# A change to a kernel

A Trainium2 kernel in raw Bass. Each change is traced through the code before it is run; then its result is given, and at the end why.

## The inputs

From the reference program:

~~~python
D_MODEL = 1024
BATCH = 1
SEQ = 512
DEPTH = 2
CHUNK = 64
HEAD_DIM = 64
N_HEADS_ATTN = 8
N_IDX_HEADS = 4
IDX_DIM = 64
TOPK_MAX = 256
Q_BLOCK = 64
N_HEADS_RET = 4
N_HEADS_MLSTM = 4
CONV_WIDTH = 4
ROPE_THETA = 10000.0
N_EXPERTS = 16
N_GROUPS = 4
EXPERTS_PER_GROUP = N_EXPERTS // N_GROUPS
TOP_K_EXPERTS = 2
D_FF_EXPERT = 256
LN_EPS = 1e-5
MIX_ATTN = N_HEADS_ATTN * HEAD_DIM
MIX_RET = N_HEADS_RET * HEAD_DIM
MIX_MLSTM = N_HEADS_MLSTM * HEAD_DIM
D_MIX = MIX_ATTN + MIX_RET + MIX_MLSTM
DEEPNORM_ALPHA = (2.0 * DEPTH) ** 0.25
DEEPNORM_BETA = (8.0 * DEPTH) ** -0.25
SPLIT_SIZES = (
    MIX_ATTN, MIX_ATTN, MIX_ATTN,
    N_IDX_HEADS * IDX_DIM, IDX_DIM, N_IDX_HEADS,
    MIX_RET, MIX_RET, MIX_RET, MIX_RET,
    MIX_MLSTM, MIX_MLSTM, MIX_MLSTM, MIX_MLSTM,
    N_HEADS_MLSTM, N_HEADS_MLSTM,
)
IN_PROJ_WIDTH = sum(SPLIT_SIZES)
SPLIT_OFFSETS = tuple(int(v) for v in np.cumsum((0,) + SPLIT_SIZES)[:-1])
SPLIT_POINTS = SPLIT_OFFSETS[1:]
B_CONV = 4
def setup_inputs(seed=0):
    out = dict(first_inputs(seed))
    for name, value in second_inputs(seed + 1).items():
        if name != "x":
            out[name + "_2"] = value
    return out
def setup_inputs(seed=0):
    import zlib
    import numpy as np
    out = dict(_drawn_inputs(seed))
    spreads = {}
    factors = {'i_bias': 48.627,
     'conv_b': 4.725,
     'rwkv_w1_2': 5.692,
     'rwkv_w2_2': 5.326,
     'rwkv_k_k_2': 3.105,
     'rwkv_ln_g_2': 3.053,
     'rwkv_ln_b_2': 6.87,
     'attn_q_g_2': 8.0,
     'attn_k_g_2': 8.0}
    for name, (base, spread) in spreads.items():
        noise = np.random.default_rng([zlib.crc32(name.encode()), seed]).standard_normal(out[name].shape)
        drawn = base * np.exp(spread * noise) if base else spread * noise
        out[name] = jnp.asarray(drawn.astype(out[name].dtype))
    for name, factor in factors.items():
        out[name] = (out[name] * factor).astype(out[name].dtype)
    return out
~~~

## The kernel

This version passes the check below. Parts that the changes do not touch are left out, as marked.

~~~python
from contextlib import ExitStack
import math
import numpy as np
import concourse.bass as bass
from concourse import mybir
from concourse.alu_op_type import AluOpType as ALU
F32 = mybir.dt.float32
F32R = mybir.dt.float32r
I32 = mybir.dt.int32
ACT = mybir.ActivationFunctionType
AX = mybir.AxisListType
P = 128
D = 1024
S = 512
DEPTH = 2
DC = D // P
ST = S // P
# ... lines 18 to 31 left out
    def __init__(self, nc, name):
        self.name = name
        self.sem = nc.alloc_semaphore(name)
        self.base = 0
        self.n = 0
    def up(self, k=1):
        self.n += k
        return self.sem
    def at(self, count):
        return self.base + count
class Core:
    def __init__(self, nc):
        self.nc = nc
        self.signals = {}
        self.blocks = []
        self.issued = 0
        self.used = 0
        self.stages = 0
        self.released = []
        self.l = 0
        self.preloads = []
        self.hold = 10 ** 6
    def sb(self, name, shape, dt=F32):
        return self.nc.alloc_sbuf_tensor(name, shape, dt)
    def sig(self, name):
        if name not in self.signals:
            self.signals[name] = Signal(self.nc, name)
        return self.signals[name]
# ... lines 60 to 95 left out
    pe.matmul(bank, w_hi, x_hi, start=first, stop=False)
    pe.matmul(bank, w_hi, x_lo, start=False, stop=False)
    return pe.matmul(bank, w_lo, x_hi, start=False, stop=last)
# ... lines 99 to 134 left out
    def __init__(self, K, x, gain, spare, columns=False):
        self.K, self.x, self.gain, self.spare, self.columns = K, x, gain, spare, columns
        self.squared, self.added, self.mean = K.sig("squared"), K.sig("squares_summed"), K.sig("mean_ready")
        self.root, self.ready = K.sig("deviation_ready"), K.sig("inverse_ready")
# ... lines 139 to 148 left out
        K = self.K
# ... lines 150 to 155 left out
        K = self.K
# ... lines 157 to 161 left out
        K = self.K
# ... lines 163 to 168 left out
def linear(K, name, x, nblk, kb=1, token_major=(), evac_v=None, evac_s=None, side=None, conv=None, tail_v=None,
           rms=None, beside=None, scalar_for=None, affine=None):
# ... lines 171 to 281 left out
        before = scalar_takes[:u + 1]
# ... lines 283 to 345 left out
    K.stage(name, tensor=pe_, vector=v_, scalar=s_, **({"gpsimd": g_} if ada or rms or beside else {}),
            **({"sync": beside.sync} if beside else {}))
def ada_part(K, v, w, i, done):
    step, summed = K.sig("v_step"), K.sig("ada_summed")
# ... lines 350 to 355 left out
        ins = v.scalar_tensor_tensor(out=part, in0=w[:, k, :], scalar=K.c_act[:, k:k + 1], in1=part, op0=ALU.mult, op1=ALU.add)
# ... lines 357 to 362 left out
        ins = pe.matmul(K.ps[:, 7, 2 * b + half:2 * b + half + 1], part, K.ones[:, 0:1], start=True, stop=True)
    ins.then_inc(summed.up(), 1)
class AdaBeside:
    def __init__(self, K, columns, nstep, rest0, rest1):
        self.K, self.columns = K, columns
        self.done, self.loaded = K.sig("ada_part_v"), [K.sig(f"ada_loaded_{i}") for i in range(2)]
        steps = nstep - (rest1 - rest0)
        self.until = [-(-len(columns) * min(n + 1, max(rest0, n + 1 - rest1 + rest0)) // steps) for n in range(nstep)]
        self.of_step = lambda n: range(self.until[n - 1] if n else 0, self.until[n])
        self.slot = lambda i: K.T2[:, (i % 2) * 8 * BC:(i % 2 + 1) * 8 * BC]
# ... lines 373 to 388 left out
    st = K.sig("v_step")
# ... lines 390 to 398 left out
def opening(K, a):
    st, summed, done = K.sig("v_step"), K.sig("ada_summed"), K.sig("ada_part_v")
    ld, ld_x, ld_w = K.sig("constants_loaded"), K.sig("tokens_loaded"), [K.sig(f"weights_loaded_{b}") for b in range(8)]
    sigmoid, act, turned, copied = K.sig("c_sigmoid"), K.sig("c_ready"), K.sig("turned"), K.sig("turned_out")
# ... lines 403 to 417 left out
    def pe_(pe):
# ... lines 419 to 425 left out
        def total(i, b):
# ... lines 427 to 452 left out
    def v_(v):
# ... lines 454 to 470 left out
        m, bias = K.mod[:, 0, 0:16], K.vec("b_ada", 0)[:, 0:16]
        v.wait_ge(tensor_done.sem, tensor_done.at(len(by_tensor)))
        v.wait_ge(summed.sem, summed.at(len(by_vector)))
        for bank, blocks in ((6, by_tensor), (7, by_vector)):
# ... lines 475 to 486 left out
class Angles:
    def __init__(self, K, a):
        self.K, self.a = K, a
        self.loaded, self.ready = K.sig("constants_loaded"), K.sig("angles_ready")
        self.pos, self.ang, self.turns, self.absolute = K.h(0), K.h(1), K.h(2), K.h(3)
    def sync(self, sp):
        K, a = self.K, self.a
        sp.dma_start(K.pos_i[:, :], bass.AP(tensor=a["positions"].tensor, offset=0, ap=[[0, P], [1, S]])).then_inc(
            self.loaded.up(16), 16)
        sp.dma_start(K.invf[:, :], a["k_invf"]).then_inc(self.loaded.up(16), 16)
    def pe(self, pe, n):
        pass
    def g(self, g):
        pass
    def v(self, v, n):
        K, st = self.K, self.K.sig("v_step")
        pos, ang, turns, absolute = self.pos, self.ang, self.turns, self.absolute
        def do(ins):
            ins.then_inc(st.up(), 1)
            v.wait_ge(st.sem, st.n)
# ... lines 507 to 525 left out
    def s(self, s, n):
        K = self.K
        if n == 6:
            s.wait_ge(self.ready.sem, self.ready.at(1))
            s.activation(K.sin[:, :], self.ang, ACT.Sin).then_inc(K.sig("s_step").up(), 1)
            s.activation(K.cos[:, :], self.absolute, ACT.Sin).then_inc(K.sig("s_step").up(), 1)
def feature_norm(K, name, src, n, mean_mat, eps, subtract, out, gain=None, bias=None, sq=None, whole=True, mult=1.0,
# ... lines 533 to 539 left out
    rows = ST * groups
    row = lambda c, t: t * groups + (0 if whole else c * halves)
    inverse = K.scr_q[0:rows, 0:P]
    spread_bank = lambda c: K.ps[:, 2 if whole else (2, 3, 5, 6)[c % 4], :]
    def pe_(pe):
# ... lines 545 to 563 left out
        for c in range(1 if whole else n):
            if c >= 4:
                pe.wait_ge(norm.sem, norm.at(c - 3))
            for t in range(ST):
                for i in range(halves):
                    r, width = row(c, t) + i, P // halves
                    one_hot = K.ident[0:rows, r:r + 1].to_broadcast([rows, width])
# ... lines 571 to 573 left out
    def v_(v):
        if subtract:
            for c in range(n):
                v.wait_ge(mean.sem, mean.at(1 if whole else c + 1))
                v.tensor_tensor(src(c), src(c), K.ps[:, 0 if whole else c % 2, :], ALU.subtract).then_inc(cent.up(), 1)
# ... lines 579 to 590 left out
        if modulate:
            out2, scale, shift = modulate
# ... lines 593 to 596 left out
    def s_(s):
        for c in range(n):
            if subtract:
# ... lines 600 to 604 left out
        s.activation(inverse, K.ps[0:rows, 4, 0:P], ACT.Sqrt, scale=mult, bias=K.eps(eps)[0:rows, :]).then_inc(sd.up(), 1)
        if bias is not None:
            for c in range(n):
# ... lines 608 to 634 stand in the diff
    ready, relu, used = K.sig("index_product"), K.sig("index_relu"), K.sig("index_summed")
    st, dl = K.sig("v_step"), K.sig("decay_loaded")
    sc, wt, pv, oe = K.sig("score_product"), K.sig("weighted"), K.sig("head_product"), K.sig("head_copied")
    swapped, copied, step = K.sig("swapped"), K.sig("swapped_copied"), K.sig("g_step")
# ... lines 639 to 643 left out
    rotated = lambda i: step.at(3 * (i + 1))
# ... lines 645 to 647 left out
    def pe_(pe):
# ... lines 649 to 655 left out
        def swap(i):
            if i >= 2:
                pe.wait_ge(copied.sem, copied.at(i - 1))
            pe.matmul(K.ps[:, 2 + i % 2, :], K.swap[:, :], turn[i], start=True, stop=True).then_inc(swapped.up(), 1)
# ... lines 660 to 691 left out
    def g_(g):
        for i, c in enumerate(turn):
            g.wait_ge(copied.sem, copied.at(i + 1))
            g.tensor_tensor(c, c, K.cos[:, :], ALU.mult).then_inc(step.up(), 1)
            g.tensor_tensor(other(i), other(i), K.sin[:, :], ALU.mult).then_inc(step.up(), 1)
# ... lines 697 to 728 left out
    def v_(v):
# ... lines 730 to 743 left out
        for t in range(ST):
            w = (t + 1) * P
            work, top = K.work[:, 0:w], K.top8[:, :]
# ... lines 747 to 758 left out
            bias = K.mask_bias(t)
# ... lines 760 to 782 left out
def softmax_attention(K, name, heads, q, k, v_raw, v_parts, scale, bias, out, tiles, k_hi, more_p, bias_source=None):
    sc, ma, ex, no = K.sig("score_product"), K.sig("masked"), K.sig("exponentials"), K.sig("normalised")
    tr, ph, pl_, pv, oe = (K.sig(n) for n in ("probs_turned", "probs_hi", "probs_lo", "head_product", "head_summed"))
    st, rs, qh, ql = K.sig("v_step"), K.sig("row_sums"), K.sig("operands_hi"), K.sig("operands_lo")
    vh, vl, mo = K.sig("values_hi"), K.sig("values_lo"), K.sig("values_moved")
# ... lines 788 to 795 left out
    turned = lambda n, w: K.ps[:, (2, 3, 7)[n % 3], 0:w]
    bank = lambda n: K.ps[:, (0, 1, 6)[n % 3], :]
    col = lambda n, i: K.cols[:, 4 * (n % 4) + i:4 * (n % 4) + i + 1]
    rows = lambda h: slice(64 * (h % 2), 64 * (h % 2) + 64)
# ... lines 800 to 869 left out
    def v_(v):
# ... lines 871 to 891 left out
        def probs_lo(n):
# ... lines 893 to 896 left out
            v.tensor_tensor(pt(h, 1)[:, blocks, t * P:w], turned(n, w).rearrange("p (b q) -> p b q", q=P),
                            pt(h, 0)[:, blocks, t * P:w].bitcast(F32), ALU.subtract).then_inc(pl_.up(), 1)
        def head_sum(h):
            v.wait_ge(mo.sem, mo.at(h + 1))
            v.tensor_tensor(out(h), K.ps[rows(h), 4 + h % 2, :], K.scr_q[rows(h), :], ALU.add).then_inc(oe.up(), 1)
# ... lines 902 to 917 left out
    def s_(s):
        def operands_hi(h):
# ... lines 920 to 923 left out
            s.copy(q_part(h, 0)[rows(h), :], q(h)).then_inc(qh.up(), 1)
        def move(h):
# ... lines 926 to 928 left out
            s.copy(K.scr_q[rows(h), :], K.ps[others(h), 4 + h % 2, :]).then_inc(mo.up(), 1)
        def exponentials(n):
            w = (items[n][1] + 1) * P
            s.wait_ge(ma.sem, ma.at(n + 1))
            if n >= 5:
                s.wait_ge(tr.sem, tr.at(n - 4))
            s.activation(p(n)[:, 0:w], a(n)[:, 0:w], ACT.Exp, bias=col(n, 1), scale=-1.0, accum_out=col(n, 2)).then_inc(ex.up(), 1)
        def probs_hi(n):
            h, t = items[n]
            w = (t + 1) * P
            s.wait_ge(tr.sem, tr.at(n + 1))
            s.copy(pt(h, 0)[:, 0:t + 1, t * P:w], turned(n, w).rearrange("p (b q) -> p b q", q=P)).then_inc(ph.up(), 1)
# ... lines 941 to 954 left out
    K.stage(name, sync=sync_, tensor=pe_, vector=v_, scalar=s_, gpsimd=g_)
class MlstmParts:
    def __init__(self, K, vt):
        big, self.rows = K.big, lambda h: slice(64 * (h % 2), 64 * (h % 2) + 64)
        self.others = lambda h: slice(64 - 64 * (h % 2), 128 - 64 * (h % 2))
        self.k = lambda h, lo: K.t1r[:, (4 * lo + h) * S:(4 * lo + h + 1) * S]
        self.k_raw = lambda h: big(18 + h // 2)[self.rows(h), :]
        self.q_raw = lambda c: big(16 + c)
        self.q = lambda c, lo: K.bigr[:, (16 + c) * S:(17 + c) * S] if lo else K.scr_r[:, (14 + c) * S:(15 + c) * S]
        values = K.hr[:, 0:4 * S].rearrange("p (t h i d) -> p t h i d", t=ST, h=4, i=2)
# ... lines 965 to 979 stand in the diff
    inverse = K.scr_q[0:n_rows, 0:P]
    def pe_(pe):
        for c in range(2):
            pe.matmul(K.ps[:, c, :], K.bd[:, :], y(c), start=True, stop=True).then_inc(mean.up(), 1)
        for c in range(2):
            pe.wait_ge(sqr.sem, sqr.at(c + 1))
            for t in range(ST):
                at = P - row(c, t)
# ... lines 988 to 997 stand in the diff
                for i in range(2):
                    r = row(c, t) + i
# ... lines 1000 to 1038 stand in the diff
            v.tensor_tensor(y(c), y(c), K.ps[:, 2 + c, :], ALU.mult).then_inc(st.up(), 1)
    def g_(g):
        lo = K.sig("operands_lo")
        for c in range(2):
            g.wait_ge(oh.sem, oh.at(c + 1))
            g.tensor_tensor(parts.q(c, 1), parts.q_raw(c), parts.q(c, 0).bitcast(F32), ALU.subtract).then_inc(lo.up(), 1)
        for c in range(2):
            g.wait_ge(sqr.sem, sqr.at(c + 1))
            g.tensor_tensor(y(c), y(c), silu(c), ALU.mult).then_inc(gated.up(), 1)
        for t in range(ST):
            g.wait_ge(vh.sem, vh.at(t + 1))
            g.tensor_tensor(parts.values(t, 1), parts.v_raw(t), parts.values(t, 0).bitcast(F32), ALU.subtract).then_inc(lo.up(), 1)
        g.wait_ge(lo.sem, lo.n)
        g.wait_ge(gated.sem, gated.at(2))
        for h in range(4):
            g.wait_ge(oh.sem, oh.at(2 + h + 1))
# ... lines 1055 to 1065 stand in the diff
        for c in range(2):
            s.copy(parts.q(c, 0), parts.q_raw(c)).then_inc(oh.up(), 1)
        s.wait_ge(summed.sem, summed.at(1))
        s.activation(inverse, K.ps[0:n_rows, 4, 0:P], ACT.Sqrt, bias=K.eps(LN_EPS)[0:n_rows, :]).then_inc(sd.up(), 1)
        for t in range(ST):
# ... lines 1071 to 1079 stand in the diff
    N = len(items)
    sc, wt, no = K.sig("score_product"), K.sig("weighted"), K.sig("decays_ready")
    wh, wl = K.sig("operands_hi"), K.sig("operands_lo")
    pv, oe, st, bc, mo = (K.sig(n) for n in ("head_product", "head_summed", "v_step", "rows_spread", "values_moved"))
    nm, dg, su = K.sig("rows_copied"), K.sig("diagonal_ready"), K.sig("weights_summed")
    de, rc, sp = K.sig("row_sums"), K.sig("inverse_ready"), K.sig("inverse_spread")
    E = lambda n: K.scr[:, (5 + n % 2) * S:(6 + n % 2) * S]
    A = lambda n: K.scr[:, (7, 8, 10, 11)[n % 4] * S:(8, 9, 11, 12)[n % 4] * S]
    total = lambda h: K.scr[:, (h % 2) * S:(h % 2 + 1) * S]
    sums, inverse = (lambda h: K.ps[:, 4, 4 * (h % 2):4 * (h % 2) + 4]), K.cols[:, 0:ST]
    A_hi, A_lo = (lambda n: K.hr[:, (4 + n % 2) * S:(5 + n % 2) * S]), (lambda n: K.hr[:, (6 + n % 2) * S:(7 + n % 2) * S])
    negM = lambda h: (K.work[:, :], K.scr[:, 9 * S:10 * S])[h % 2]
    dgb = lambda n: (K.scr_p[:, :], K.scr_p2[:, :])[n % 2]
    rows, others = parts.rows, parts.others
    bank = lambda n: K.ps[:, n % 2, :]
    def pe_(pe):
# ... lines 1096 to 1103 stand in the diff
                pe.wait_ge(wt.sem, wt.at(n - 1))
            k_hi, k_lo = (parts.k(h, i)[:, t * P:(t + 1) * P] for i in range(2))
            q_hi, q_lo = (parts.q(h // 2, i)[:, t * P:S] for i in range(2))
# ... lines 1107 to 1110 left out
        def head(n):
            h, t = items[n]
            w, first, last = S - t * P, t == 0, t == ST - 1
# ... lines 1114 to 1119 left out
            pe.matmul(num, parts.v(h, t), A_lo(n)[:, 0:w], start=False, stop=last, skip_group_check=True).then_inc(pv.up(), 1)
# ... lines 1121 to 1145 left out
    def v_(v):
        def finish(h):
            r = rows(h)
            v.wait_ge(mo.sem, mo.at(h + 1))
# ... lines 1150 to 1153 left out
        def divisor(h):
# ... lines 1155 to 1157 left out
            v.tensor_tensor(inverse, sums(h), K.e_cols[:, :, h], ALU.max).then_inc(st.up(), 1)
# ... lines 1159 to 1169 left out
        def low(n):
# ... lines 1171 to 1174 left out
            v.tensor_tensor(A_lo(n)[:, 0:w], A(n)[:, 0:w], A_hi(n)[:, 0:w].bitcast(F32), ALU.subtract).then_inc(wl.up(), 1)
# ... lines 1176 to 1252 left out
def turn_to_tokens(K, name, srcs, dst):
    rd, fr = K.sig("turned"), K.sig("turned_out")
    def pe_(pe):
        for c, src in enumerate(srcs):
            if c >= 4:
                pe.wait_ge(fr.sem, fr.at(c - 3))
            for t in range(ST):
                ins = pe.transpose(K.ps[:, c % 4, t * P:(t + 1) * P], src[:, t * P:(t + 1) * P], K.ident[:, :])
            ins.then_inc(rd.up(), 1)
    def v_(v):
        for c in range(len(srcs)):
            v.wait_ge(rd.sem, rd.at(c + 1))
            v.tensor_copy(dst(c), K.ps[:, c % 4, :].rearrange("p (t d) -> p t d", d=P)).then_inc(fr.up(), 1)
    K.stage(name, tensor=pe_, vector=v_)
def masked_products(K, name, jobs, lhs, rhs, weigh):
    rd, fr = K.sig("batch_product"), K.sig("batch_out")
    items = [(j, b) for j in range(jobs) for b in range(4)]
    def pe_(pe):
        for n, (j, b) in enumerate(items):
            if n >= 2:
                pe.wait_ge(fr.sem, fr.at(n - 1))
            for i in (0, 2, 1, 3):
                ins = pe.matmul(K.ps[:, 2 * (n % 2) + i // 2, (i % 2) * P:(i % 2 + 1) * P],
                                lhs(j, 4 * b + i), rhs(j, 4 * b + i), start=True, stop=True)
                if i in (1, 3):
                    ins.then_inc(rd.up(), 1)
    def v_(v):
        for n, (j, b) in enumerate(items):
            v.wait_ge(rd.sem, rd.at(2 * (n + 1)))
            m = 2 * (n % 2)
            weigh(v, j, b, K.ps[:, m:m + 2, 0:2 * P].rearrange("p h (i c) -> p h i c", c=P)).then_inc(fr.up(), 1)
    K.stage(name, tensor=pe_, vector=v_)
def unit_lower_inverse(K, NT, T, TT, X, NO, conv=None):
    cacc, csg, cdone = K.sig("conv_sum"), K.sig("conv_sigmoid"), K.sig("conv_done")
    CA, CG = (lambda i: K.big(29 + i % 2)), (lambda i: (K.big(31), K.work[:, :])[i % 2])
    off, xr, xc, tr, up = K.sig("joining_part"), K.sig("x_product"), K.sig("x_copied"), K.sig("t_product"), K.sig("t_updated")
    items = [(lev, b) for lev in range(1, 6) for b in range(4)]
    bank = lambda i: K.ps[:, i, :].rearrange("p (i c) -> p i c", c=P)
# ... lines 1291 to 1302 left out
        d, x, step = 3 - j, conv[0][i], K.sig("v_step")
# ... lines 1304 to 1392 left out
        ins = eng.scalar_tensor_tensor(out=out[:, d:S], in0=x[:, 0:S - d], scalar=weight(j), in1=out[:, d:S],
                                       op0=ALU.mult, op1=ALU.add)
# ... lines 1395 to 1399 left out
    acc, sg, st = K.sig("conv_sum"), K.sig("conv_sigmoid"), K.sig("v_step")
# ... lines 1401 to 1416 left out
    acc, sg, done, st = K.sig("conv_sum"), K.sig("conv_sigmoid"), K.sig("conv_done"), K.sig("v_step")
# ... lines 1418 to 1420 left out
    def v_(v):
        def finish(i):
            v.wait_ge(sg.sem, sg.at(i + 1))
            v.tensor_tensor(chunks[i], A(i), G(i), ALU.mult).then_inc(done.up(), 1)
        for i in range(n):
            if i >= 2:
                v.wait_ge(done.sem, done.at(i - 1))
            convolve(v, st, A(i), chunks[i], lambda j: weight(j, i), None).then_inc(acc.up(), 1)
            if i >= 1:
                finish(i - 1)
        finish(n - 1)
# ... lines 1432 to 1437 left out
    K.stage(name, vector=v_, scalar=s_)
# ... lines 1439 to 1446 left out
    def v_(v):
        for i, (o, y, g) in enumerate(pairs):
            v.wait_ge(sg.sem, sg.at(i + 1))
            if silu:
                v.tensor_tensor(G(i), G(i), g, ALU.mult).then_inc(K.sig("v_step").up(), 1)
                v.wait_ge(K.sig("v_step").sem, K.sig("v_step").n)
            v.tensor_tensor(o, y, G(i), ALU.mult).then_inc(us.up(), 1)
    K.stage(name, scalar=s_, vector=v_)
def route(K, hT, Pm, Pm_t, const, group_of, w_src, moe):
    rd, sg, st = K.sig("router_product"), K.sig("router_sigmoid"), K.sig("v_step")
    turned, raw, hi_ready, lo_ready = K.sig("h_turned"), K.sig("h_copied"), K.sig("h_token_hi"), K.sig("h_token_lo")
# ... lines 1458 to 1461 left out
    at = P + SLOTS * P
    strict, iota, slot_no, block_no = const[:, 0:P], const[:, P:at], const[:, at:at + SLOTS], const[:, at + SLOTS:at + 2 * SLOTS]
    G4 = [P, 4 * ST, 4]
    big = 1.0e30
# ... lines 1466 to 1471 left out
    count, blocks, first, pos = (K.scr[:, 1376 + 4 * i:1380 + 4 * i] for i in range(4))
# ... lines 1473 to 1535 left out
        def do(ins):
            ins.then_inc(st.up(), 1)
            v.wait_ge(st.sem, st.n)
# ... lines 1539 to 1576 left out
        do(v.scalar_tensor_tensor(out=place, in0=first.unsqueeze(1).to_broadcast([P, ST, 4]), scalar=float(P), in1=place,
                                  op0=ALU.mult, op1=ALU.add))
# ... lines 1579 to 1584 left out
        do(v.scalar_tensor_tensor(out=biased, in0=mask1, scalar=-big, in1=biased, op0=ALU.mult, op1=ALU.add))
# ... lines 1586 to 1609 left out
class ExpertBlocks:
    def __init__(self, K):
        n_pairs = 4 * SLOTS
        self.K = K
        self.steps = [(0, 0), (0, 1)]
        for n in range(n_pairs):
            self.steps += [(n + 1, 0), (n + 1, 1)] if n + 1 < n_pairs else []
            self.steps.append((n, 2))
        self.index = {step: s for s, step in enumerate(self.steps)}
        self.start = [self.loaded(s).n for s in range(MOE_RING)]
# ... lines 1620 to 1624 left out
        K, i = self.K, s % MOE_RING
# ... lines 1626 to 1632 left out
        K, i = self.K, s % MOE_HI
# ... lines 1634 to 1636 left out
def expert_products(K, hT, group_of, w_src, moe):
    used, w_hi, w_lo = K.sig("expert_block_used"), K.sig("weight_hi"), K.sig("weight_lo")
    sg_ready, hid_ready, turned = K.sig("hidden_sigmoid"), K.sig("hidden_ready"), K.sig("hidden_turned")
    t_hi, t_lo, y_hi, y_lo = K.sig("hidden_hi"), K.sig("hidden_lo"), K.sig("block_out_hi"), K.sig("block_out_lo")
    st = K.sig("v_step")
# ... lines 1642 to 1650 left out
    def pe_(pe):
# ... lines 1652 to 1667 left out
        def down(n):
# ... lines 1669 to 1675 left out
            for f in range(2):
                x_hi, x_lo = (hidT(n, i)[:, f * P:(f + 1) * P] for i in range(2))
                first, last = e == 0 and f == 0, e == 3 and f == 1
# ... lines 1679 to 1717 left out
    def v_(v):
        def split(s):
            if s < NB:
                v.wait_ge(w_hi.sem, w_hi.at(s + 1))
                v.tensor_tensor(moe.slot(s)[1], moe.slot(s)[0], moe.hi(s).bitcast(F32), ALU.subtract).then_inc(w_lo.up(), 1)
        def out_lo(b):
            for half in range(2):
                v.wait_ge(y_hi.sem, y_hi.at(2 * b + half + 1))
                v.tensor_tensor(y_part(1, b, half), four(y_bank(b, half)), y_part(0, b, half).bitcast(F32),
                                ALU.subtract).then_inc(y_lo.up(), 1)
        for s in range(4):
            split(s)
        for n in range(N):
# ... lines 1731 to 1739 left out
            v.tensor_tensor(hidT(n, 1), turn_bank(n), hidT(n, 0).bitcast(F32), ALU.subtract).then_inc(t_lo.up(), 1)
# ... lines 1741 to 1754 left out
        K.hold = 10 ** 6
# ... lines 1756 to 1758 left out
    def pe_(pe):
        for c in range(DC):
            if c >= 4:
                pe.wait_ge(free.sem, free.at(c - 3))
            for b in range(SLOTS):
                for part in range(2):
                    ins = pe.matmul(K.ps[:, c % 4, :], y[part][:, c, b * P:(b + 1) * P], Pm_t[:, b, :],
                                    start=(b == 0 and part == 0), stop=(b == SLOTS - 1 and part == 1))
            ins.then_inc(ready.up(), 1)
    def v_(v):
        for c in range(DC):
            v.wait_ge(ready.sem, ready.at(c + 1))
            evac(v, c // 2, c % 2, K.ps[:, c % 4, :]).then_inc(free.up(), 1)
# ... lines 1772 to 1783 left out
def add_gated(K, gate):
    def evac(v, j, i, ps):
        c = 2 * j + i
        t = (K.rstd, K.work)[c % 2][:, :]
        used = K.sig("bank_free_v")
        if c >= 2:
            v.wait_ge(used.sem, used.at(c - 1))
        v.tensor_scalar(t, ps, gate[:, c:c + 1], None, ALU.mult).then_inc(K.sig("v_step").up(), 1)
# ... lines 1792 to 1797 stand in the diff
    mod = K.mod[:, l, :]
    big = K.big
    vt = K.BIG[:, 24 * S:32 * S].rearrange("p (t c) -> p t c", c=1024)
    st = K.sig("v_step")
# ... lines 1802 to 1805 left out
    def evac_s(s, j, i, ps):
        if j < IN_F:
            return s.copy(big(2 * j + i), ps)
# ... lines 1809 to 1835 stand in the diff
                        lambda h: big(10 + h // 2)[rows(h), :], lambda h: big(12 + h // 2)[rows(h), :],
                        lambda h, b: vt[:, b, 512 + 64 * h:576 + 64 * h], lambda h: K.t2(4 + h // 2)[rows(h), :],
# ... lines 1838 to 1845 left out
    softmax_attention(K, "sparse_attention", 8, lambda h: big(h // 2)[rows(h), :],
                      lambda c: (big(4 + c), rounded(4 + c)),
                      lambda t: vt[:, t, 0:512].rearrange("p (h d) -> p h d", d=64), sparse_values,
                      0.125, lambda h, t: K.mask_bias(t), lambda h: K.t2(h // 2)[rows(h), :],
                      [rounded(8), rounded(9), rounded(22), K.work_r[:, :]],
# ... lines 1851 to 1857 stand in the diff
    K.preloads.append((K.BIG[:, 16 * SLOTS * P:16 * SLOTS * P + a["k_moe"].shape[1]], a["k_moe"]))
    K.hold = K.used + 4
    linear(K, "w_out", K.t2, 4, evac_v=add_gated(K, mod[:, 16:24]))
    lg, lb = K.vec("ln_mix_g", l), K.vec("ln_mix_b", l)
    feature_norm(K, "mix_norm", K.x, DC, K.mean_d, LN_EPS, True, K.x, gain=lambda c: lg[:, c:c + 1],
                 bias=lambda c: lb[:, c:c + 1], sq=sq, modulate=(K.h, mod[:, 32:40], mod[:, 24:32]))
    experts(K, a["w_moe"][l], mod[:, 40:48])
    lg2, lb2 = K.vec("ln_ffn_g", l), K.vec("ln_ffn_b", l)
    feature_norm(K, "ffn_norm", K.x, DC, K.mean_d, LN_EPS, True, K.x, gain=lambda c: lg2[:, c:c + 1],
                 bias=lambda c: lb2[:, c:c + 1], sq=sq,
# ... lines 1868 to 1872 left out
def shift_difference(v, st, out, x):
    v.tensor_tensor(out[:, :, 1:S], x[:, :, 0:S - 1], x[:, :, 1:S], ALU.subtract).then_inc(st.up(), 1)
# ... lines 1875 to 1878 left out
    st, mx, us = K.sig("v_step"), K.sig("lora_mixed"), K.sig("lora_mixed_used")
# ... lines 1880 to 1888 left out
    def v_(v):
        shift_difference(v, st, dh, hh)
        for k in range(DC):
            for i in range(3):
                if k >= 2:
                    v.wait_ge(us.sem, us.at(k - 1))
                v.scalar_tensor_tensor(out=mixed(k, i), in0=dh[:, k, :], scalar=mu[:, 8 * i + k:8 * i + k + 1],
                                       in1=hh[:, k, :], op0=ALU.mult, op1=ALU.add).then_inc(mx.up(), 1)
# ... lines 1897 to 1935 left out
def rwkv_prepare(K):
    st = K.sig("v_step")
# ... lines 1938 to 1952 left out
            v.wait_ge(K.sig("v_step").sem, K.sig("v_step").n)
# ... lines 1954 to 1956 left out
            v.wait_ge(K.sig("v_step").sem, K.sig("v_step").n)
            v.scalar_tensor_tensor(out=K.big(4 + c), in0=t, scalar=1.0, in1=K.big(4 + c), op0=ALU.add, op1=ALU.mult).then_inc(K.sig("v_step").up(), 1)
            v.wait_ge(K.sig("v_step").sem, K.sig("v_step").n)
# ... lines 1960 to 1963 left out
            v.wait_ge(K.sig("v_step").sem, K.sig("v_step").n)
    def mix_v(g):
        x, d, step = by(K.BIG, 8), by(K.scr, 8), K.sig("g_step")
# ... lines 1967 to 1975 left out
    rd = K.sig("bonus_sum")
    def pe_(pe):
        for c in range(4):
            pe.matmul(K.ps[:, c, :], K.bd[:, :], K.scr[:, c * S:(c + 1) * S], start=True, stop=True).then_inc(rd.up(), 1)
    def v_(v):
        for c in range(4):
            v.wait_ge(rd.sem, rd.at(c + 1))
            v.scalar_tensor_tensor(out=K.t2(c), in0=K.ps[:, c, :], scalar=64.0, in1=K.big(8 + c),
                                   op0=ALU.mult, op1=ALU.mult).then_inc(st.up(), 1)
            v.wait_ge(st.sem, st.n)
# ... lines 1986 to 1988 left out
    sums, exps = K.sig("log_sums"), K.sig("exponentials")
    L, E2 = (lambda c: K.scr[:, c * S:(c + 1) * S]), (lambda c: K.scr[:, (4 + c) * S:(5 + c) * S])
    per_chunk = 3
    def v_(v):
        def scale(c):
# ... lines 1994 to 2025 left out
    st = K.sig("v_step")
# ... lines 2027 to 2040 left out
    at, bt, rt, kt = tile_of(K.H, 0), tile_of(K.H, 4), tile_of(K.BIG, 0), tile_of(K.BIG, 4)
# ... lines 2042 to 2138 left out
    st, hv, hs, tr = K.sig("v_step"), K.sig("rows_from_v"), K.sig("rows_from_s"), K.sig("a_turned")
    R = lambda i, p=0: K.scr[p:p + 4, i * S:(i + 1) * S]
# ... lines 2141 to 2176 left out
        s.wait_ge(K.sig("s_step").sem, K.sig("s_step").n)
        s.activation(R(5, 32), R(5, 32), ACT.Ln, bias=1.0).then_inc(hs.up(), 1)
# ... lines 2179 to 2182 left out
    def pe_(pe):
        pe.wait_ge(hv.sem, hv.at(4))
        pe.wait_ge(hs.sem, hs.at(5))
        for i, row in enumerate((0, 1, 4, 3)):
            for t in range(ST):
                ins = pe.transpose(K.ps[:, 0, 16 * i + 4 * t:16 * i + 4 * t + 4], R(row)[:, t * P:(t + 1) * P],
                                   K.ident[0:4, 0:4])
        ins.then_inc(tr.up(), 1)
    K.stage("gdn_rows", vector=v_, scalar=s_, tensor=pe_)
def gdn_pairs(K, q, k, NT, QK):
    st, sp_, ex, pr, cl = K.sig("v_step"), K.sig("rows_spread"), K.sig("decays_ready"), K.sig("pair_product"), K.sig("head_done")
    ar = K.sig("argument_ready")
    bank = lambda i: K.ps[:, i, :].rearrange("p (i c) -> p i c", c=P)
# ... lines 2196 to 2238 left out
    sr, sc, yr, st = K.sig("state_product"), K.sig("state_scaled"), K.sig("y_product"), K.sig("v_step")
# ... lines 2240 to 2306 left out
    def __init__(self, K, gain):
        self.K, self.gain = K, gain
    def pe(self, pe, n):
        pass
    def s(self, s, n):
        pass
    def g(self, g):
        pass
    def sync(self, sp):
        pass
    def v(self, v, n):
        K, c = self.K, n - 2
        if 0 <= c < DC:
            v.scalar_tensor_tensor(out=K.h(c), in0=K.x(c), scalar=self.gain[:, c:c + 1], in1=K.rstd[:, :],
                                   op0=ALU.mult, op1=ALU.mult).then_inc(K.sig("v_step").up(), 1)
def even_layer(K, a):
    big = K.big
    sq = lambda i: K.scr[:, i * S:(i + 1) * S]
    st = K.sig("v_step")
# ... lines 2326 to 2339 left out
        y, step = K.T2[:, 0:4 * S], K.sig("g_step")
# ... lines 2341 to 2409 left out
    def __init__(self, K, a, i, gain):
        self.K, self.source, self.weight, self.gain = K, a["p"][i].rearrange("(t p) d -> p t d", p=P), a["ple_proj"][i], gain
        self.staging = K.T2[:, 0:2 * S].rearrange("p (t d) -> p t d", t=ST)
        self.pt, self.w = (lambda k: K.t2(2 + k)), K.T2[:, 4 * S:8 * S]
        self.loaded, self.turned, self.copied = K.sig("tokens_loaded"), K.sig("turned"), K.sig("turned_out")
        self.product, self.out, self.squared = K.sig("embedding_product"), K.sig("embedding_out"), K.sig("embedding_squared")
        self.added, self.mean = K.sig("embedding_summed"), K.sig("embedding_mean")
        self.root = K.sig("s_step")
        self.square, self.total, self.inverse = (lambda c: K.t2(c % 2)), K.scr_q[:, :], K.work[:, :]
        self.tiles = lambda n: range(2 * (n - 4), 2 * (n - 4) + 2) if 4 <= n < 8 else ()
    def sync(self, sp):
        sp.dma_start(self.staging, self.source).then_inc(self.loaded.up(16), 16)
        sp.dma_start(self.w, self.weight).then_inc(self.loaded.up(16), 16)
# ... lines 2423 to 2457 left out
    def g(self, g):
        for c in range(DC):
            g.wait_ge(self.squared.sem, self.squared.at(c + 1))
            if c == 0:
                g.tensor_copy(self.total, self.square(c)).then_inc(self.added.up(), 1)
            else:
                g.wait_ge(self.added.sem, self.added.at(c))
                g.tensor_tensor(self.total, self.total, self.square(c), ALU.add).then_inc(self.added.up(), 1)
# ... lines 2466 to 2476 left out
def mlp_and_embedding(K, a, i):
# ... lines 2478 to 2484 left out
    linear(K, "mlp_w1", K.x, 16, evac_v=square, rms=RmsBeside(K, K.x, lambda c: g[:, c:c + 1], lambda c: K.big(24 + c)),
           beside=Embedding(K, a, i, K.vec("ple_norm_g", i)))
# ... lines 2487 to 2497 left out
def store_out(K, out):
    rd, fr, so = K.sig("turned"), K.sig("turned_out"), K.sig("out_stored")
    tok = K.BIG[:, 0:4 * D].rearrange("p (t d) -> p t d", t=ST)
    def pe_(pe):
        for n in range(2 * ST):
            t, half = n // 2, n % 2
            if n >= 4:
                pe.wait_ge(fr.sem, fr.at(n - 3))
            for c in range(4):
                ins = pe.transpose(K.ps[:, n % 4, c * P:(c + 1) * P], K.x(4 * half + c)[:, t * P:(t + 1) * P], K.ident[:, :])
            ins.then_inc(rd.up(), 1)
    def v_(v):
        for n in range(2 * ST):
            t, half = n // 2, n % 2
            v.wait_ge(rd.sem, rd.at(n + 1))
            v.tensor_copy(tok[:, t, half * S:(half + 1) * S], K.ps[:, n % 4, :]).then_inc(fr.up(), 1)
# ... lines 2514 to 2597 left out
def shape_constants():
    i = np.arange(P)
    ident = np.eye(P, dtype=np.float32)
    swap = np.zeros((P, P), np.float32)
# ... lines 2602 to 2632 left out
def lay_out(inp):
# ... lines 2634 to 2657 left out
    out["vecs"] = np.ascontiguousarray(np.concatenate(cols, axis=1))
    w_in = []
    for l in range(DEPTH):
        w = f("w_in")[l]
        z = lambda n: np.zeros((D, n), np.float32)
# ... lines 2663 to 2669 stand in the diff
    out["w_out"] = stacked(f("w_out"))
    gate_up = np.concatenate([f("w_gate"), f("w_up")], axis=3).reshape(DEPTH, 4, 4, 2, 4, P, 512)
    gate_up = gate_up.transpose(0, 1, 2, 3, 5, 4, 6).reshape(DEPTH, 4, 4, 2, P, 8 * BC)
    down = f("w_down").reshape(DEPTH, 4, 4, 1, 2, P, D).transpose(0, 1, 2, 3, 5, 4, 6).reshape(DEPTH, 4, 4, 1, P, 8 * BC)
    out["w_moe"] = np.ascontiguousarray(np.concatenate([gate_up, down], axis=3))
    e = f("even_w_in_2")[0]
    out["even_in"] = block_layout(np.concatenate(
        [e[:, :3584], e[:, 3584:3588], np.zeros((D, 28), np.float32), e[:, 3588:3592], np.zeros((D, 220), np.float32)], axis=1))
    out["lora1"] = block_layout(np.concatenate([f("rwkv_w1_2")[0], f("rwkv_a1_2")[0], f("rwkv_g1_2")[0]], axis=1))
# ... lines 2679 to 2743 left out
~~~

## The check

Each version is built for the chip and then run in the instruction-level simulator with its race detector on. The run must end, and the outputs must be finite and agree with the reference within bounds. A version can fail by a data race, a semaphore race, a deadlock, NaN or inf, wrong values, a read of memory that it has not written, or a refusal by the build. The simulator fills memory that was never written with NaN and refuses most reads of bytes that still belong to an earlier tile.

## Change 1, to the kernel above

~~~diff
--- before.py
+++ after.py
@@ -608,27 +608,6 @@
                 s.wait_ge(norm.sem, norm.at(c + 1))
                 s.activation(out(c), out(c), ACT.Identity, bias=bias(c)).then_inc(biased.up(), 1)
     K.stage(name, tensor=pe_, vector=v_, scalar=s_, **({"gpsimd": gpsimd} if gpsimd else {}))
-def rope(K, name, chunks):
-    sw, ro, po = K.sig("swapped"), K.sig("rotated"), K.sig("cosine_part")
-    st = K.sig("v_step")
-    def pe_(pe):
-        for i, c in enumerate(chunks):
-            if i >= 4:
-                pe.wait_ge(ro.sem, ro.at(i - 3))
-            pe.matmul(K.ps[:, i % 4, :], K.swap[:, :], c, start=True, stop=True).then_inc(sw.up(), 1)
-    def pool_(g):
-        for i, c in enumerate(chunks):
-            g.wait_ge(sw.sem, sw.at(i + 1))
-            g.tensor_tensor(c, c, K.cos[:, :], ALU.mult).then_inc(po.up(), 1)
-    def v_(v):
-        for i, c in enumerate(chunks):
-            t = K.scr[:, (i % 2) * S:(i % 2 + 1) * S]
-            v.wait_ge(sw.sem, sw.at(i + 1))
-            v.tensor_tensor(t, K.ps[:, i % 4, :], K.sin[:, :], ALU.mult).then_inc(st.up(), 1)
-            v.wait_ge(st.sem, st.n)
-            v.wait_ge(po.sem, po.at(i + 1))
-            v.tensor_tensor(c, c, t, ALU.add).then_inc(ro.up(), 1)
-    K.stage(name, tensor=pe_, gpsimd=pool_, vector=v_)
 def index_and_retention(K, iq, ik, iw, turn, q, k, vtok, out, decays, gates, silus):
     gate = K.sig("gate_sigmoid")
     topk, heads = S // 4, 4
@@ -965,15 +944,11 @@
         self.values = lambda t, lo: values[:, t, :, lo, :]
         self.v_raw = lambda t: vt[:, t, 768:1024].rearrange("p (h d) -> p h d", d=64)
         self.v = lambda h, t: K.hr[:, (4 * t + h) * P:(4 * t + h + 1) * P]
-def mlstm_opening(K, rows, parts, y, silu):
+def mlstm_opening(K, parts, y, silu):
     mean, cent, sqr, summed = K.sig("mean_ready"), K.sig("centred"), K.sig("squared"), K.sig("squares_summed")
     inv, spr, gated, sd = K.sig("inverse_ready"), K.sig("inverse_spread"), K.sig("gate_used"), K.sig("deviation_ready")
-    st, hv, hs, tr = K.sig("v_step"), K.sig("rows_from_v"), K.sig("rows_from_s"), K.sig("a_turned")
+    st = K.sig("v_step")
     oh, vh = K.sig("operands_hi"), K.sig("values_hi")
-    R = lambda i, p=0: K.scr[p:p + 4, i * S:(i + 1) * S]
-    ones_row = K.scr[0:4, 9 * S:10 * S]
-    gi, gf = rows[0:4, :], rows[32:36, :]
-    bias_i, bias_f = K.vec("gate_bias", K.l)[0:4, 0:1], K.vec("gate_bias", K.l)[32:36, 0:1]
     sq = lambda c: K.scr[:, (5 + c) * S:(6 + c) * S]
     n_rows = 4 * ST
     row = lambda c, t: t * 4 + 2 * c
@@ -988,10 +963,6 @@
                 ins = pe.matmul(K.ps[0:n_rows, 4, 0:P], K.window_half[:, at:at + n_rows], sq(c)[:, t * P:(t + 1) * P],
                                 start=(c == 0 and t == 0), stop=(c == 1 and t == ST - 1))
         ins.then_inc(summed.up(), 1)
-        pe.wait_ge(hv.sem, hv.at(2))
-        for t in range(ST):
-            ins = pe.transpose(K.ps[:, 7, 4 * t:4 * t + 4], gi[:, t * P:(t + 1) * P], K.ident[0:4, 0:4])
-        ins.then_inc(tr.up(), 1)
         pe.wait_ge(inv.sem, inv.at(1))
         for c in range(2):
             for t in range(ST):
@@ -1000,39 +971,15 @@
                     one_hot = K.ident[0:n_rows, r:r + 1].to_broadcast([n_rows, 64])
                     ins = pe.matmul(K.ps[64 * i:64 * i + 64, 2 + c, t * P:(t + 1) * P], one_hot, inverse, start=True, stop=True)
             ins.then_inc(spr.up(), 1)
-        pe.wait_ge(hv.sem, hv.at(3))
-        for t in range(ST):
-            ins = pe.transpose(K.ps[:, 6, 4 * t:4 * t + 4], R(1)[:, t * P:(t + 1) * P], K.ident[0:4, 0:4])
-        ins.then_inc(tr.up(), 1)
     def v_(v):
-        v.tensor_scalar(gf, gf, bias_f, None, ALU.add).then_inc(st.up(), 1)
-        v.wait_ge(st.sem, st.n)
-        v.scalar_tensor_tensor(out=R(0, 32), in0=gf, scalar=-1.0, in1=gf, op0=ALU.mult, op1=ALU.max).then_inc(hv.up(), 1)
-        v.wait_ge(hv.sem, hv.at(1))
-        v.tensor_scalar(gf, gf, 0.0, None, ALU.min).then_inc(st.up(), 1)
-        v.memset(ones_row, 1.0).then_inc(st.up(), 1)
         for c in range(2):
             v.wait_ge(mean.sem, mean.at(c + 1))
             v.tensor_tensor(y(c), y(c), K.ps[:, c, :], ALU.subtract).then_inc(cent.up(), 1)
         for h in range(4):
             for lo in range(2):
                 v.memset(parts.k(h, lo)[parts.others(h), :].bitcast(F32), 0.0).then_inc(st.up(), 1)
-        v.wait_ge(st.sem, st.n)
-        v.wait_ge(hs.sem, hs.at(1))
-        v.tensor_tensor(R(0), gf, R(0, 32), ALU.subtract).then_inc(st.up(), 1)
-        v.wait_ge(st.sem, st.n)
-        v.tensor_tensor_scan(R(1), ones_row, R(0), 0.0, ALU.mult, ALU.add).then_inc(st.up(), 1)
-        v.wait_ge(st.sem, st.n)
-        v.scalar_tensor_tensor(out=gi, in0=gi, scalar=bias_i, in1=R(1), op0=ALU.add, op1=ALU.subtract).then_inc(hv.up(), 1)
-        v.wait_ge(hv.sem, hv.at(2))
-        v.tensor_tensor_scan(R(2), ones_row, gi, 0.0, ALU.mult, ALU.max).then_inc(st.up(), 1)
         v.wait_ge(sd.sem, sd.at(1))
         v.reciprocal(inverse, inverse).then_inc(inv.up(), 1)
-        v.wait_ge(st.sem, st.n)
-        v.tensor_tensor(R(1), R(1), R(2), ALU.add).then_inc(hv.up(), 1)
-        v.tensor_scalar(R(3), R(2), -1.0, None, ALU.mult).then_inc(st.up(), 1)
-        v.wait_ge(tr.sem, tr.at(1))
-        v.tensor_copy(K.a_cols[:, :, :], K.ps[:, 7, 0:ST * 4].rearrange("p (t h) -> p t h", h=4)).then_inc(st.up(), 1)
         for c in range(2):
             v.wait_ge(spr.sem, spr.at(c + 1))
             v.wait_ge(gated.sem, gated.at(c + 1))
@@ -1055,11 +1002,6 @@
             r = parts.rows(h)
             g.tensor_tensor(parts.k(h, 1)[r, :], parts.k_raw(h), parts.k(h, 0)[r, :].bitcast(F32), ALU.subtract).then_inc(lo.up(), 1)
     def s_(s):
-        step = K.sig("s_step")
-        s.wait_ge(hv.sem, hv.at(1))
-        s.activation(R(0, 32), R(0, 32), ACT.Exp, scale=-1.0).then_inc(step.up(), 1)
-        s.wait_ge(step.sem, step.n)
-        s.activation(R(0, 32), R(0, 32), ACT.Ln, bias=1.0).then_inc(hs.up(), 1)
         for c in range(2):
             s.wait_ge(cent.sem, cent.at(c + 1))
             s.activation(sq(c), y(c), ACT.Square).then_inc(sqr.up(), 1)
@@ -1071,9 +1013,6 @@
             s.copy(parts.values(t, 0), parts.v_raw(t)).then_inc(vh.up(), 1)
         for h in range(4):
             s.copy(parts.k(h, 0)[parts.rows(h), :], parts.k_raw(h)).then_inc(oh.up(), 1)
-        s.wait_ge(tr.sem, tr.at(2))
-        s.activation(K.e_cols[:, :, :], K.ps[:, 6, 0:4 * ST].rearrange("p (t h) -> p t h", h=4), ACT.Exp,
-                     scale=-1.0).then_inc(step.up(), 1)
     K.stage("mlstm_opening", vector=v_, scalar=s_, tensor=pe_, gpsimd=g_)
 def mlstm(K, parts, out, gates):
     items = [(h, t) for h in range(4) for t in range(ST)]
@@ -1096,8 +1035,8 @@
         def spread(h):
             if h >= 1:
                 pe.wait_ge(nm.sem, nm.at(h))
-            one_hot = K.ident[0:4, h:h + 1].to_broadcast([4, P])
-            pe.matmul(K.ps[:, 6, :], one_hot, K.scr[0:4, 3 * S:4 * S], start=True, stop=True).then_inc(bc.up(), 1)
+            one_hot = K.ident[32:36, 32 + h:33 + h].to_broadcast([4, P])
+            pe.matmul(K.ps[:, 6, :], one_hot, K.big(23)[32:36, :], start=True, stop=True).then_inc(bc.up(), 1)
         def score(n):
             h, t = items[n]
             if n >= 2:
@@ -1792,6 +1731,89 @@
         v.wait_ge(K.sig("v_step").sem, K.sig("v_step").n)
         return v.scalar_tensor_tensor(out=K.x(c), in0=K.x(c), scalar=ALPHA, in1=t, op0=ALU.mult, op1=ALU.add)
     return evac
+class MixerBeside:
+    def __init__(self, K, angles):
+        self.K, self.angles = K, angles
+        self.swapped, self.rotated, self.tr = K.sig("swapped"), K.sig("rotated"), K.sig("a_turned")
+        self.hv, self.hs = K.sig("rows_from_v"), K.sig("rows_from_s")
+        self.out_v, self.out_s = K.sig("bank_free_v"), K.sig("bank_free_s")
+        self.chunks = [K.big(8), K.big(9), K.big(22)]
+        self.gi, self.gf, self.least = K.big(23)[0:4, :], K.big(23)[32:36, :], K.big(23)[32:36, :]
+        self.absolute, self.forgets, self.total = K.work[32:36, :], K.work[0:4, :], K.rstd[0:4, :]
+    def sync(self, sp):
+        if self.angles:
+            self.angles.sync(sp)
+    def g(self, g):
+        pass
+    def pe(self, pe, n):
+        K = self.K
+        if n in (8, 9, 12):
+            i = (8, 9, 12).index(n)
+            pe.wait_ge(*((self.out_s.sem, self.out_s.at(5)) if i == 1 else (self.out_v.sem, self.out_v.at((5, 0, 12)[i]))))
+            if i >= 1:
+                pe.wait_ge(self.rotated.sem, self.rotated.at(i))
+            pe.matmul(K.ps[:, 6, :], K.swap[:, :], self.chunks[i], start=True, stop=True).then_inc(self.swapped.up(), 1)
+        if n == 14:
+            pe.wait_ge(self.rotated.sem, self.rotated.at(3))
+            pe.wait_ge(self.hv.sem, self.hv.at(3))
+            for t in range(ST):
+                tokens = slice(t * P, (t + 1) * P)
+                pe.transpose(K.ps[:, 6, 8 * t:8 * t + 8], K.big(23)[0:8, tokens], K.ident[0:8, 0:8])
+                ins = pe.transpose(K.ps[:, 6, 32 + 4 * t:36 + 4 * t], self.total[:, tokens], K.ident[0:4, 0:4])
+            ins.then_inc(self.tr.up(), 1)
+    def s(self, s, n):
+        K, step = self.K, self.K.sig("s_step")
+        if self.angles:
+            self.angles.s(s, n)
+        if n == 12:
+            s.wait_ge(self.hv.sem, self.hv.at(1))
+            s.activation(self.absolute, self.absolute, ACT.Exp, scale=-1.0).then_inc(step.up(), 1)
+            s.wait_ge(step.sem, step.n)
+            s.activation(self.absolute, self.absolute, ACT.Ln, bias=1.0).then_inc(self.hs.up(), 1)
+        if n == 15:
+            s.wait_ge(self.hv.sem, self.hv.at(4))
+            s.activation(K.e_cols[:, :, :], K.e_cols[:, :, :], ACT.Exp, scale=-1.0).then_inc(step.up(), 1)
+    def v(self, v, n):
+        K, st, hv = self.K, self.K.sig("v_step"), self.hv
+        def do(ins):
+            ins.then_inc(st.up(), 1)
+            v.wait_ge(st.sem, st.n)
+        if self.angles:
+            self.angles.v(v, n)
+        if n in (9, 10, 13):
+            i = (9, 10, 13).index(n)
+            c, t = self.chunks[i], K.rstd[:, :]
+            if i == 0 and self.angles:
+                v.wait_ge(K.sig("s_step").sem, K.sig("s_step").at(2))
+            v.wait_ge(self.swapped.sem, self.swapped.at(i + 1))
+            do(v.tensor_tensor(t, K.ps[:, 6, :], K.sin[:, :], ALU.mult))
+            do(v.tensor_tensor(c, c, K.cos[:, :], ALU.mult))
+            v.tensor_tensor(c, c, t, ALU.add).then_inc(self.rotated.up(), 1)
+        bias = K.vec("gate_bias", K.l)
+        if n == 12:
+            v.wait_ge(self.out_s.sem, self.out_s.at(12))
+            do(v.tensor_scalar(self.gf, self.gf, bias[32:36, 0:1], None, ALU.add))
+            v.scalar_tensor_tensor(out=self.absolute, in0=self.gf, scalar=-1.0, in1=self.gf, op0=ALU.mult, op1=ALU.max).then_inc(hv.up(), 1)
+            v.wait_ge(hv.sem, hv.at(1))
+            do(v.tensor_scalar(self.gf, self.gf, 0.0, None, ALU.min))
+        if n == 13:
+            ones = K.ones[0:4, 0:1].to_broadcast([4, S])
+            v.wait_ge(self.rotated.sem, self.rotated.at(3))
+            v.wait_ge(self.hs.sem, self.hs.at(1))
+            do(v.tensor_tensor(self.forgets, self.gf, self.absolute, ALU.subtract))
+            do(v.tensor_tensor_scan(self.total, ones, self.forgets, 0.0, ALU.mult, ALU.add))
+            v.scalar_tensor_tensor(out=self.gi, in0=self.gi, scalar=bias[0:4, 0:1], in1=self.total, op0=ALU.add,
+                                   op1=ALU.subtract).then_inc(hv.up(), 1)
+            v.wait_ge(hv.sem, hv.at(2))
+            do(v.tensor_tensor_scan(self.forgets, ones, self.gi, 0.0, ALU.mult, ALU.max))
+            v.tensor_tensor(self.total, self.total, self.forgets, ALU.add).then_inc(hv.up(), 1)
+            v.tensor_scalar(self.least, self.forgets, -1.0, None, ALU.mult).then_inc(st.up(), 1)
+        if n == 15:
+            v.wait_ge(self.tr.sem, self.tr.at(1))
+            turned = K.ps[:, 6, 0:32].rearrange("p (t h) -> p t h", h=8)
+            v.tensor_copy(K.e_cols[:, :, :], K.ps[:, 6, 32:48].rearrange("p (t h) -> p t h", h=4)).then_inc(hv.up(), 1)
+            v.tensor_copy(K.a_cols[:, :, :], turned[:, :, 0:4]).then_inc(st.up(), 1)
+            v.tensor_copy(K.iw[:, :, :], turned[:, :, 4:8]).then_inc(st.up(), 1)
 IN_F, IN_TOK = 12, 4
 def first_layer(K, a, l):
     K.l = l
@@ -1809,27 +1831,16 @@
         return s.copy(vt[:, i, (j - IN_F) * BC:(j - IN_F + 1) * BC], ps[:, 0:BC])
     cw, cb = K.vec("conv_w", l), K.vec("conv_b", l)
     columns = [(0, b) for b in range(8, 24)] + [(1, b) for b in range(8)] if l == 0 else [(1, b) for b in range(8, 24)]
-    first = {}
+    first = {"beside": MixerBeside(K, Angles(K, a) if l == 0 else None)}
     if l == 0:
         K.preloads += [(K.swap[:, :], a["k_swap"]), (K.bd[:, :], a["k_bd"]), (K.tri[:, :, :], a["k_tri"]),
                        (K.wr[:, :, :], a["w_router"]),
                        (K.br[:, :], bass.AP(tensor=a["b_router"].tensor, offset=0, ap=[[0, P], [1, 16]]))]
-        first = {"affine": (mod[:, 8:16], mod[:, 0:8], K.h), "beside": Angles(K, a)}
+        first["affine"] = (mod[:, 8:16], mod[:, 0:8], K.h)
     linear(K, "w_in", K.x if l == 0 else K.h, IN_F + IN_TOK, token_major=range(IN_F, IN_F + IN_TOK), evac_v=evac_v, evac_s=evac_s,
            side=[(a["w_ada"][m, b, 0], m, b) for m, b in columns],
            conv=(16, *conv_beside(K, [big(16 + c) for c in range(4)], lambda j, c: cw[:, 4 * j + c:4 * j + c + 1],
                                   lambda c: cb[:, c:c + 1], K.h)), **first)
-    rd = K.sig("index_weights")
-    def pe_(pe):
-        for t in range(ST):
-            ins = pe.transpose(K.ps[:, 0, 4 * t:4 * t + 4], big(23)[64:68, t * P:(t + 1) * P], K.ident[64:68, 64:68])
-        ins.then_inc(rd.up(), 1)
-    def v_(v):
-        v.wait_ge(rd.sem, rd.at(1))
-        v.tensor_copy(K.iw[:, :, :], K.ps[:, 0, 0:16].rearrange("p (t h) -> p t h", h=4)).then_inc(st.up(), 1)
-        v.wait_ge(st.sem, st.n)
-    K.stage("index_weights", tensor=pe_, vector=v_)
-    rope(K, "rope_index", [big(c) for c in (8, 9, 22)])
     rows = lambda h: slice(64 * (h % 2), 64 * (h % 2) + 64)
     index_and_retention(K, lambda h, t: big(8 + h // 2)[rows(h), t * P:(t + 1) * P], lambda h: big(22)[rows(h), :], K.iw,
                         [big(c) for c in (12, 10, 13, 11, 0, 1, 2, 3, 4, 5, 6, 7)],
@@ -1851,7 +1862,7 @@
                       lambda c: (K.t2r[:, 3 * S:4 * S], K.rstd_r[:, :])[c % 2], [K.t2(6), K.t2(7)])
     sq = lambda i: K.scr[:, i * S:(i + 1) * S]
     parts = MlstmParts(K, vt)
-    mlstm_opening(K, big(23), parts, lambda c: K.t2(4 + c), lambda c: big(14 + c))
+    mlstm_opening(K, parts, lambda c: K.t2(4 + c), lambda c: big(14 + c))
     mlstm(K, parts, lambda h: K.t2(6 + h // 2)[rows(h), :], lambda c: big(20 + c))
     feature_norm(K, "mlstm_norm", lambda c: K.t2(6 + c), 2, K.bd, LN_EPS, True, lambda c: K.t2(6 + c), sq=sq,
                  whole=False)
@@ -2663,7 +2674,7 @@
         aq, ak, av, iq, ik, iw, rq, rk, rv, rg, mq, mk, mv, mo, mi, mf = np.split(
             w, np.cumsum([512, 512, 512, 256, 64, 4] + [256] * 8 + [4]), axis=1)
         w_in.append(block_layout(np.concatenate(
-            [aq, ak, iq, rq, rk, rg, mq, mk, mo, ik, ik, mi, z(28), mf, z(28), iw, z(60), av, rv, mv], axis=1)))
+            [aq, ak, iq, rq, rk, rg, mq, mk, mo, ik, ik, mi, iw, z(24), mf, z(92), av, rv, mv], axis=1)))
     out["w_in"] = np.stack(w_in)
     stacked = lambda ws: np.stack([block_layout(w) for w in ws])
     out["w_ada"] = stacked(f("w_ada"))
~~~

### Trace

1. Hunks in order:
 - `rope` goes: `swapped`, `rotated`, `cosine_part`, banks 0 to 3, `K.scr`.
 - `mlstm_opening` loses its gate rows: `R(0..3)`, `hv`, `hs`, `tr`, banks 6 and 7, `ones_row`, the writes of `K.a_cols` and `K.e_cols`.
 - `mlstm.spread` takes `K.big(23)[32:36]` and `K.ident[32:36, 32+h]` in place of `K.scr[0:4, 3S:4S]`.
 - New `MixerBeside`: bank 6, `K.work`, `K.rstd`, big(8), big(9), big(22), big(23), run inside `w_in`.
 - `first_layer` passes it as `beside` in both layers and drops the stages `index_weights` and `rope_index`; the `k_swap` preload stays as it was.
 - `mlstm_opening` is called without big(23).
 - `lay_out` moves `iw` beside `mi`.

2. Layout. Chunk 23 was mi 4, z 28, mf 4, z 28, iw 4, z 60 = 128. It is now mi 4, iw 4, z 24, mf 4, z 92 = 128. So mi is in rows 0:4, iw in 4:8, mf in 32:36. The class reads `big(23)[0:4]`, `[32:36]` and transposes `[0:8]`, taking columns 0:4 for `a_cols` and 4:8 for `iw`. The gate bias stays at rows 0:4 and 32:36. The three agree.

3. Evacuation counts. `evac_s` writes `big(2 * j + i)`. With one chunk of each pair per engine, big(8) is the fifth on vector, big(9) the fifth on scalar, big(22) the twelfth on vector and big(23) the twelfth on scalar. The waits are `out_v.at(5)`, `out_s.at(5)`, `out_v.at(12)` and, for the gates, `out_s.at(12)`. All four fit. The body of `linear` is left out, so the pairing is taken from `evac_s`.

4. Bank 6 between swaps. PE at n=8 writes it and raises `swapped` to 1. Vector at n=9 reads it, then raises `rotated` to 1 by a later instruction following a `do` wait. PE at n=9 waits `rotated.at(1)`, at n=12 `rotated.at(2)`, at n=14 `rotated.at(3)`. Each overwrite follows its read. Whether other `linear` matmuls use bank 6 is left out.

5. Does the handshake cycle? PE 8 feeds vector 9, vector 9 feeds PE 9, PE 9 feeds vector 10, PE 12 feeds vector 13, vector 13 feeds PE 14, PE 14 feeds vector 15. Only vector 9 to PE 9 has equal n; its result depends on where `linear` calls the two hooks, which is left out. Nothing printed makes a cycle.

6. Gate arithmetic. n=12: gf plus bias, `absolute` = max(-gf, gf), `hv`=1, gf = min(gf, 0). Scalar at n=12 waits `hv.at(1)`, takes Exp, waits for it, takes Ln, `hs`=1. Vector at n=13 waits `hs.at(1)`, subtracts into `forgets`, scans into `total`, makes gi (`hv`=2), waits, scans the maximum into `forgets`, adds into `total` (`hv`=3), and writes minus the maximum into rows 32:36. These are the old values of R(0), R(1), gi, R(2), R(3). Is `least` written over an unread gf? gf's last read ended under a `do`. `total` sits on `K.rstd[0:4]`, the rotation scratch, and `rotated.at(3)` is waited first. Two-input operations have both inputs in one quadrant: gf and absolute at 32, the others at 0.

7. Columns. PE at n=14 waits `hv.at(3)`, covering gi and total. The transposes fill columns 0:32 and 32:48 of bank 6, disjoint. Vector at n=15 waits `tr.at(1)` and copies three pieces; the first raises `hv` to 4, and scalar at n=15 waits for 4 before its in-place Exp. This gives exp(-total), the old `e_cols`. Counts 1 to 4 all come from one engine in order.

8. `mlstm.spread`. Operands and one-hot both start at partition 32, rows 32:36 with column 32+h. big(23) was formerly kept until `mlstm_opening`; no printed write of it falls between there and `mlstm`, whose outputs go to T2 and whose gates are big(20) and big(21).

9. `K.sin` and `K.cos` in layer 0. They are made in the same stage by scalar at n=6, two `s_step` increments. Vector at n=9 waits `s_step.at(2)` before reading either. The next scalar `s_step` of the class is at n=12. Closed by that wait.

10. Who writes `K.swap` before PE at n=8? The only printed load is `K.preloads += [(K.swap[:, :], a["k_swap"]), ...]`, put on the list just before `linear(K, "w_in", ...)`. The first read used to be in stage `rope_index`, two stages later: `w_in`, then `index_weights`, then `rope_index`. Now `pe.matmul(K.ps[:, 6, :], K.swap[:, :], self.chunks[i], ...)` stands inside `w_in`, the very stage for which the preload is queued.

11. Which wait orders that read? At i=0 PE waits `out_v.at(5)`, a vector evacuation of a product of weights and tokens; later `rotated`. Neither counts the swap DMA. The Trainium skill's DMA page says the ordering available is the full completion semaphore, and that sharing a queue or engine is not a substitute. Other same-stage loads do carry their own signal: `Angles.sync` raises `constants_loaded` and `Embedding.sync` raises `tokens_loaded`. The preload signal and its wait are left out; no wait on it is added to `MixerBeside`.

12. Could the load simply be early? Timing may let the bytes land before n=8, giving right numbers, but landing in time does not by itself order a write for the race detector. In layer 1 the matrix is already there and stage boundaries have passed.

13. Weighing: layout, counts, arithmetic and reuse of bank 6 hold in the printed lines. The open place is the layer-0 read of `K.swap`, moved ahead into its own preload's stage without a wait. The forecast is an unordered DMA write against a PE read; the remaining doubt is the unseen preload handling, which might wait within the stage.

Verdict before the run: it fails with a data race (chance of passing: 40 in 100).

### Result

The version passed the check. It also gave the right result on a Trainium2 chip.

## Why change 1 passed

A near version failed with a data race:

~~~text
PsumBankConflict: PSUM bank conflict (core 0): PE WRITE(ps) and the earlier PE WRITE(ps) both use PSUM bank 6, partitions 0-31, and nothing orders them: the earlier instruction is PE instruction #999 and engine PE is only synchronized with PE instructions through #901. PSUM collision: two Tensor Engine matmuls from different row tiles (stationary operands at SBUF partitions 0 and 64, tiling mode 32x128) write the same PSUM bank quadrant (partitions 0-127 and 0-127) without ordering. The PE array runs different row tiles of one tiling mode concurrently; on trn2 this is NRT error 1004 (PSUM_COLLISION) at 4 or more fp32 columns per matmul and silently wrong sums at 1-2 columns.
[cut]
~~~

From that version to this one:

~~~diff
--- before.py
+++ after.py
@@ -1759,7 +1759,6 @@
             for t in range(ST):
                 tokens = slice(t * P, (t + 1) * P)
-                pe.transpose(K.ps[:, 6, 4 * t:4 * t + 4], self.gi[:, tokens], K.ident[0:4, 0:4])
-                pe.transpose(K.ps[:, 6, 16 + 4 * t:20 + 4 * t], self.total[:, tokens], K.ident[0:4, 0:4])
-                ins = pe.transpose(K.ps[:, 6, 32 + 4 * t:36 + 4 * t], K.big(23)[64:68, tokens], K.ident[64:68, 64:68])
+                pe.transpose(K.ps[:, 6, 8 * t:8 * t + 8], K.big(23)[0:8, tokens], K.ident[0:8, 0:8])
+                ins = pe.transpose(K.ps[:, 6, 32 + 4 * t:36 + 4 * t], self.total[:, tokens], K.ident[0:4, 0:4])
             ins.then_inc(self.tr.up(), 1)
     def s(self, s, n):
@@ -1773,7 +1772,6 @@
             s.activation(self.absolute, self.absolute, ACT.Ln, bias=1.0).then_inc(self.hs.up(), 1)
         if n == 15:
-            s.wait_ge(self.tr.sem, self.tr.at(1))
-            s.activation(K.e_cols[:, :, :], K.ps[:, 6, 16:32].rearrange("p (t h) -> p t h", h=4), ACT.Exp,
-                         scale=-1.0).then_inc(step.up(), 1)
+            s.wait_ge(self.hv.sem, self.hv.at(4))
+            s.activation(K.e_cols[:, :, :], K.e_cols[:, :, :], ACT.Exp, scale=-1.0).then_inc(step.up(), 1)
     def v(self, v, n):
         K, st, hv = self.K, self.K.sig("v_step"), self.hv
@@ -1813,6 +1811,8 @@
         if n == 15:
             v.wait_ge(self.tr.sem, self.tr.at(1))
-            v.tensor_copy(K.a_cols[:, :, :], K.ps[:, 6, 0:16].rearrange("p (t h) -> p t h", h=4)).then_inc(st.up(), 1)
-            v.tensor_copy(K.iw[:, :, :], K.ps[:, 6, 32:48].rearrange("p (t h) -> p t h", h=4)).then_inc(st.up(), 1)
+            turned = K.ps[:, 6, 0:32].rearrange("p (t h) -> p t h", h=8)
+            v.tensor_copy(K.e_cols[:, :, :], K.ps[:, 6, 32:48].rearrange("p (t h) -> p t h", h=4)).then_inc(hv.up(), 1)
+            v.tensor_copy(K.a_cols[:, :, :], turned[:, :, 0:4]).then_inc(st.up(), 1)
+            v.tensor_copy(K.iw[:, :, :], turned[:, :, 4:8]).then_inc(st.up(), 1)
 IN_F, IN_TOK = 12, 4
 def first_layer(K, a, l):
@@ -2675,5 +2675,5 @@
             w, np.cumsum([512, 512, 512, 256, 64, 4] + [256] * 8 + [4]), axis=1)
         w_in.append(block_layout(np.concatenate(
-            [aq, ak, iq, rq, rk, rg, mq, mk, mo, ik, ik, mi, z(28), mf, z(28), iw, z(60), av, rv, mv], axis=1)))
+            [aq, ak, iq, rq, rk, rg, mq, mk, mo, ik, ik, mi, iw, z(24), mf, z(92), av, rv, mv], axis=1)))
     out["w_in"] = np.stack(w_in)
     stacked = lambda ws: np.stack([block_layout(w) for w in ws])
~~~

The easiest place to break is the group of transposes into bank 6 at n=14. The rule is on the PSUM page and in the message: two TensorE writes from different row tiles of one tiling mode into one bank and quadrant are not ordered by the PE queue. `pe.transpose(K.ps[:, 6, 8 * t:8 * t + 8], K.big(23)[0:8, tokens], K.ident[0:8, 0:8])` and the following transpose of `self.total` both start at partition 0, so all of them use one row tile. The packing `ik, ik, mi, iw, z(24), mf, z(92)` makes this possible, because it puts `iw` in rows 4:8 beside `mi`.

The near version transposed `K.big(23)[64:68, tokens]` with `K.ident[64:68, 64:68]` between transposes of operands at partition 0. Its message names exactly that: stationary operands at partitions 0 and 64, mode 32x128, bank 6. The ids do not say which transposes formed the pair; likely those neighbours.

The near version also let ScalarE and VectorE both wait only on `tr.at(1)` and read bank 6, a collision by the PSUM page (the message shown does not report it). Now VectorE alone reads that bank, and ScalarE waits `hv.at(4)` and works on `K.e_cols`.

The trace in hindsight. The facts that steps 10 to 12 read from the printed lines hold, but the forecast that step 13 drew from them was wrong. It took "no wait on it is added to `MixerBeside`" as evidence of an unordered `K.swap` read. The removed `rope` shows how little this proves: its `pe_` multiplied by `K.swap[:, :]` with only a wait on `ro`, and none at all for the first four chunks. So `rope` did not wait on that load in the printed code either, though it ran two stages later; what orders the load, in the preload handling or elsewhere, is left out. The forecast therefore rested on lines that nobody could read; the run reported no race there.

Step 7 called the transposes "disjoint" by columns only. Disjoint columns of one bank and quadrant do not protect against different row tiles; the equal start partition 0 in the printed operands does. Step 7's result stands, but the reason was missing. It rightly followed `hv.at(4)` to the scalar Exp, without noting that this also keeps ScalarE out of bank 6. Steps 2 and 3 recount correctly.

To carry over. When small transposes or matmuls are gathered into one PSUM bank, compare the start partitions of their operands as well as their output columns, and check that ScalarE and VectorE do not read that bank on the same wait. A missing consumer wait for a preload is weak evidence while the code that issues and orders the preload is not shown.
